# Gate low-rank projection packed into one stationary tile, masked full-height GLA state matmuls, and a finer-grained start-up

A Trainium2 kernel in Tile, reviewed for correctness before it was run.

## The reference

~~~python
import jax, jax.numpy as jnp
from jax import lax
import numpy as np
D_MODEL = 2048
BATCH = 1
SEQ = 256
DEPTH = 1
GLA_WIDTH = D_MODEL // 2
ATT_WIDTH = D_MODEL - GLA_WIDTH
MIX_WIDTH = GLA_WIDTH + ATT_WIDTH
GLA_HEADS = 4
GLA_DV = GLA_WIDTH // GLA_HEADS
GLA_DK = GLA_DV // 2
GLA_QK = GLA_HEADS * GLA_DK
GLA_GATE_RANK = 16
GLA_GATE_TAU = 16.0
GLA_CHUNK = 64
ATT_HD = 128
ATT_HEADS = ATT_WIDTH // ATT_HD
DIL_CONFIGS = ((128, 1), (512, 4), (2048, 16))
ATT_BLOCK = 128
ROPE_THETA = 10000.0
D_FF = 5632
FFN_RESIDUAL_WEIGHT = 0.5
EPS = 1e-6
IN_SIZES = (GLA_QK, GLA_QK, GLA_WIDTH, GLA_GATE_RANK, GLA_WIDTH, ATT_WIDTH, ATT_WIDTH, ATT_WIDTH)
D_IN = sum(IN_SIZES)
kernel_name = "hymba_gla_dilated_macaron_layer"
def rms_norm(x, g):
    xf = x.astype(jnp.float32)
    y = xf * lax.rsqrt(jnp.mean(xf * xf, axis=-1, keepdims=True) + EPS)
    return (y * g.astype(jnp.float32)).astype(x.dtype)
def swiglu(x, w_gate, w_up, w_down):
    return (jax.nn.silu(x @ w_gate) * (x @ w_up)) @ w_down
def rope(x, pos):
    half = x.shape[-1] // 2
    inv_freq = 1.0 / (ROPE_THETA ** (jnp.arange(half, dtype=jnp.float32) / half))
    ang = pos.astype(jnp.float32)[:, None] * inv_freq[None, :]
    cos = jnp.cos(ang)[None, :, None, :]
    sin = jnp.sin(ang)[None, :, None, :]
    xf = x.astype(jnp.float32)
    x1, x2 = xf[..., :half], xf[..., half:]
    out = jnp.concatenate([x1 * cos - x2 * sin, x2 * cos + x1 * sin], axis=-1)
    return out.astype(x.dtype)
def gla_chunked(q, k, v, log_a):
    B, S, H, DK = q.shape
    DV = v.shape[-1]
    C = GLA_CHUNK
    n = S // C
    def chunks(t):
        return t.astype(jnp.float32).reshape(B, n, C, H, t.shape[-1]).transpose(1, 0, 3, 2, 4)
    qc = chunks(q) * (DK ** -0.5)
    kc = chunks(k)
    vc = chunks(v)
    b = jnp.cumsum(chunks(log_a), axis=3)
    b_ref = b[:, :, :, C // 2 - 1:C // 2, :]
    b_last = b[:, :, :, C - 1:, :]
    scores = jnp.einsum('nbhid,nbhjd->nbhij', qc * jnp.exp(b - b_ref), kc * jnp.exp(b_ref - b))
    causal = jnp.tril(jnp.ones((C, C), dtype=bool))
    o_intra = jnp.einsum('nbhij,nbhjv->nbhiv', jnp.where(causal, scores, 0.0), vc)
    q_inter = qc * jnp.exp(b)
    k_state = kc * jnp.exp(b_last - b)
    decay = jnp.exp(b_last[:, :, :, 0, :])
    def step(state, xs):
        q_i, k_i, v_i, d_i = xs
        o = jnp.einsum('bhcd,bhdv->bhcv', q_i, state)
        state = d_i[..., None] * state + jnp.einsum('bhcd,bhcv->bhdv', k_i, v_i)
        return state, o
    state0 = jnp.zeros((B, H, DK, DV), jnp.float32)
    _, o_inter = lax.scan(step, state0, (q_inter, k_state, vc, decay))
    o = o_intra + o_inter
    return o.transpose(1, 0, 3, 2, 4).reshape(B, S, H, DV)
def dilated_branch(q, k, v, window, dilation):
    B, S, H, D = q.shape
    r = dilation
    L = S // r
    steps = window // dilation
    blk = ATT_BLOCK
    nb = -(-L // blk)
    Lp = nb * blk
    def to_blocks(t):
        t = t.reshape(B, L, r, H, D).transpose(0, 2, 1, 3, 4)
        t = jnp.pad(t, ((0, 0), (0, 0), (0, Lp - L), (0, 0), (0, 0)))
        return t.reshape(B, r, nb, blk, H, D)
    qb, kb, vb = to_blocks(q), to_blocks(k), to_blocks(v)
    def with_prev(t):
        prev = jnp.concatenate([jnp.zeros_like(t[:, :, :1]), t[:, :, :-1]], axis=2)
        return jnp.concatenate([prev, t], axis=3)
    kk, vv = with_prev(kb), with_prev(vb)
    s = jnp.einsum('brnqhd,brnkhd->brnhqk', qb.astype(jnp.float32), kk.astype(jnp.float32)) * (D ** -0.5)
    qi = jnp.arange(blk)[:, None] + blk
    kj = jnp.arange(2 * blk)[None, :]
    dist = qi - kj
    band = (dist >= 0) & (dist <= steps)
    first = (jnp.arange(nb) == 0)[:, None, None]
    mask = band[None] & ~(first & (kj < blk)[None])
    s = jnp.where(mask[None, None, :, None, :, :], s, -jnp.inf)
    m = jnp.max(s, axis=-1, keepdims=True)
    p = jnp.exp(s - m)
    l = jnp.sum(p, axis=-1, keepdims=True)
    o = jnp.einsum('brnhqk,brnkhd->brnqhd', p / l, vv.astype(jnp.float32))
    lse = (m + jnp.log(l))[..., 0]
    o = o.reshape(B, r, Lp, H, D)[:, :, :L].transpose(0, 2, 1, 3, 4).reshape(B, S, H, D)
    lse = lse.transpose(0, 1, 2, 4, 3).reshape(B, r, Lp, H)[:, :, :L]
    lse = lse.transpose(0, 2, 1, 3).reshape(B, S, H)
    return o, lse
def dilated_attention(q, k, v):
    outs, lses = [], []
    for window, dilation in DIL_CONFIGS:
        o_i, lse_i = dilated_branch(q, k, v, window, dilation)
        outs.append(o_i)
        lses.append(lse_i)
    w = jax.nn.softmax(jnp.stack(lses, axis=0), axis=0)
    return jnp.sum(w[..., None] * jnp.stack(outs, axis=0), axis=0)
def setup_inputs(seed: int = 0) -> dict:
    key = jax.random.key(seed)
    ks = jax.random.split(key, 20)
    f32 = jnp.float32
    def w(k_, shape, fan_in):
        return jax.random.normal(k_, shape, f32) * (fan_in ** -0.5)
    def gain(k_, n):
        return 1.0 + 0.02 * jax.random.normal(k_, (DEPTH, n), f32)
    return {
        "x": jax.random.normal(ks[0], (BATCH, SEQ, D_MODEL), f32),
        "ffn1_norm": gain(ks[1], D_MODEL),
        "ffn1_w_gate": w(ks[2], (DEPTH, D_MODEL, D_FF), D_MODEL),
        "ffn1_w_up": w(ks[3], (DEPTH, D_MODEL, D_FF), D_MODEL),
        "ffn1_w_down": w(ks[4], (DEPTH, D_FF, D_MODEL), D_FF),
        "mix_norm": gain(ks[5], D_MODEL),
        "w_in": w(ks[6], (DEPTH, D_MODEL, D_IN), D_MODEL),
        "gla_gate_up": w(ks[7], (DEPTH, GLA_GATE_RANK, GLA_QK), GLA_GATE_RANK),
        "gla_gate_bias": 0.1 * jax.random.normal(ks[8], (DEPTH, GLA_QK), f32),
        "gla_out_norm": gain(ks[9], GLA_DV),
        "att_q_norm": gain(ks[10], ATT_HD),
        "att_k_norm": gain(ks[11], ATT_HD),
        "w_out": w(ks[12], (DEPTH, MIX_WIDTH, D_MODEL), MIX_WIDTH),
        "ffn2_norm": gain(ks[13], D_MODEL),
        "ffn2_w_gate": w(ks[14], (DEPTH, D_MODEL, D_FF), D_MODEL),
        "ffn2_w_up": w(ks[15], (DEPTH, D_MODEL, D_FF), D_MODEL),
        "ffn2_w_down": w(ks[16], (DEPTH, D_FF, D_MODEL), D_FF),
    }
def reference(x, ffn1_norm, ffn1_w_gate, ffn1_w_up, ffn1_w_down, mix_norm, w_in,
              gla_gate_up, gla_gate_bias, gla_out_norm, att_q_norm, att_k_norm, w_out,
              ffn2_norm, ffn2_w_gate, ffn2_w_up, ffn2_w_down):
    B, S, _ = x.shape
    pos = jnp.arange(S)
    split_points = list(np.cumsum(IN_SIZES)[:-1])
    for l in range(DEPTH):
        x = x + FFN_RESIDUAL_WEIGHT * swiglu(rms_norm(x, ffn1_norm[l]), ffn1_w_gate[l], ffn1_w_up[l], ffn1_w_down[l])
        h = rms_norm(x, mix_norm[l])
        z = h @ w_in[l]
        q_g, k_g, v_g, g_low, r_g, q_a, k_a, v_a = jnp.split(z, split_points, axis=-1)
        gate_logit = (g_low @ gla_gate_up[l] + gla_gate_bias[l]).astype(jnp.float32)
        log_a = jax.nn.log_sigmoid(gate_logit) / GLA_GATE_TAU
        o_g = gla_chunked(q_g.reshape(B, S, GLA_HEADS, GLA_DK),
                          k_g.reshape(B, S, GLA_HEADS, GLA_DK),
                          v_g.reshape(B, S, GLA_HEADS, GLA_DV),
                          log_a.reshape(B, S, GLA_HEADS, GLA_DK))
        o_g = rms_norm(o_g, gla_out_norm[l]).reshape(B, S, GLA_WIDTH)
        o_g = (o_g * jax.nn.silu(r_g.astype(jnp.float32))).astype(x.dtype)
        qa = rope(rms_norm(q_a.reshape(B, S, ATT_HEADS, ATT_HD), att_q_norm[l]), pos)
        ka = rope(rms_norm(k_a.reshape(B, S, ATT_HEADS, ATT_HD), att_k_norm[l]), pos)
        va = v_a.reshape(B, S, ATT_HEADS, ATT_HD)
        o_a = dilated_attention(qa, ka, va).reshape(B, S, ATT_WIDTH).astype(x.dtype)
        x = x + jnp.concatenate([o_g, o_a], axis=-1) @ w_out[l]
        x = x + FFN_RESIDUAL_WEIGHT * swiglu(rms_norm(x, ffn2_norm[l]), ffn2_w_gate[l], ffn2_w_up[l], ffn2_w_down[l])
    return x
_drawn_inputs = setup_inputs
def setup_inputs(seed=0):
    import zlib
    import numpy as np
    out = dict(_drawn_inputs(seed))
    spreads = {}
    factors = {'ffn1_norm': 5.268,
     'mix_norm': 3.346,
     'gla_gate_bias': 3.629,
     'gla_out_norm': 7.094,
     'att_q_norm': 8.0,
     'att_k_norm': 8.0,
     'ffn2_norm': 7.601}
    for name, (base, spread) in spreads.items():
        noise = np.random.default_rng([zlib.crc32(name.encode()), seed]).standard_normal(out[name].shape)
        drawn = base * np.exp(spread * noise) if base else spread * noise
        out[name] = __import__('jax').numpy.asarray(drawn.astype(out[name].dtype))
    for name, factor in factors.items():
        out[name] = (out[name] * factor).astype(out[name].dtype)
    return out
~~~

## The kernel before

This version passed the check below.

~~~python
import concourse.bass as bass
import concourse.tile as tile
from concourse import mybir
F32 = mybir.dt.float32
F32R = mybir.dt.float32r
U32 = mybir.dt.uint32
AF = mybir.ActivationFunctionType
ALU = mybir.AluOpType
AX = mybir.AxisListType
P = 128
S = 256
D = 2048
FF = 5632
KT = D // P
FT = FF // P
NT = S // P
EPS = 1e-6
WBUF = 4
WARM = 7
GH, GDK, GDV, RANK = 4, 128, 256, 16
AH, HD = 8, 128
C_QG, C_KG, C_VG, C_GL, C_RG, C_QA, C_KA, C_VA = 0, 512, 1024, 2048, 2064, 3088, 4112, 5136
def layer_kernel(tc, x, xT, gains, gla_gate_up, gla_gate_bias, gla_out_norm, att_q_norm, att_k_norm,
                 w_ff1, w_dn1, w_mix, w_low, w_out, w_ff2, w_dn2, c_sq, c_rope, c_mask, out):
    nc = tc.nc
    out = out[0]
    PSUM = bass.MemoryType.PSUM
    from contextlib import ExitStack
    with ExitStack() as es:
        cst = es.enter_context(tc.tile_pool(name="cst", bufs=1))
        wp = es.enter_context(tc.tile_pool(name="wp", bufs=2))
        pacc = es.enter_context(tc.tile_pool(name="pacc", bufs=6, space=PSUM))
        ptp = es.enter_context(tc.tile_pool(name="ptp", bufs=2, space=PSUM))
        def acc_bank():
            return pacc.tile([P, 512], F32, name="acc", tag="acc")
        def t512(name):
            return cst.tile([P, 512], F32, name=name, tag="t512", bufs=4)
        def tp_bank():
            return ptp.tile([P, 512], F32, name="tp", tag="tp")
        xs = cst.tile([P, NT * D + 224], F32, name="xs")[:, :NT * D].rearrange("p (t d) -> p t d", t=NT)
        hh = cst.tile([P, KT, S], F32R, name="hh")
        hl = cst.tile([P, KT, S], F32R, name="hl")
        ident = cst.tile([P, P], F32, name="ident")
        gT = cst.tile([P, 3 * KT], F32, name="gT")
        mhalf = cst.tile([P, 8], F32, name="mhalf")
        ss = cst.tile([P, NT, 4], F32, name="ss")
        ssum = cst.tile([P, NT], F32, name="ssum")
        rt = cst.tile([P, NT], F32, name="rt")
        rq = cst.tile([P, 48], F32, name="rq")[:, :NT]
        junk = cst.tile([P, 512], F32, name="junk")
        nc.vector.memset(mhalf, -0.5)
        warm = t512("warm")
        nc.vector.memset(warm, 0.0)
        wb = tp_bank()
        for _ in range(WARM):
            nc.tensor.matmul(wb[:, :P], lhsT=warm[:, :P], rhs=warm[:, :P], start=True, stop=True)
        nc.scalar.activation(junk[:, 0:8], mhalf, AF.Silu)
        nc.scalar.dma_start(gT, gains)
        nc.gpsimd.dma_start(ident, c_sq[:, 0:P])
        def transpose(dst, src):
            n = src.shape[0]
            nc.tensor.transpose(dst, src, ident[:n, :n])
        def split(dst_h, dst_l, src):
            nc.scalar.activation(dst_h, src, AF.Copy)
            nc.vector.tensor_sub(dst_l, src, dst_h.bitcast(F32))
        def norm_block(t, c, gi):
            b = tp_bank()
            for j in range(4):
                transpose(b[:, j * P:(j + 1) * P], xs[:, t, (4 * c + j) * P:(4 * c + j + 1) * P])
            hf = t512("hf").rearrange("p (j q) -> p j q", j=4)
            g = gT[:, gi * KT + 4 * c:gi * KT + 4 * c + 4].unsqueeze(2).to_broadcast([P, 4, P])
            nc.vector.tensor_mul(hf, b.rearrange("p (j q) -> p j q", j=4), g)
            split(hh[:, 4 * c:4 * c + 4, t * P:(t + 1) * P], hl[:, 4 * c:4 * c + 4, t * P:(t + 1) * P], hf)
        def stat_block(t, c):
            nc.scalar.activation(junk, xs[:, t, c * 512:(c + 1) * 512], AF.Square, accum_out=ss[:, t, c:c + 1])
        def rsqrt(dst, src):
            nc.gpsimd.tensor_tensor(dst, src, mhalf[:, :src.shape[-1]], op=ALU.pow)
        def norm_finish(t):
            nc.vector.tensor_reduce(ssum[:, t:t + 1], ss[:, t, :], axis=AX.X, op=ALU.add)
            nc.vector.tensor_scalar(ssum[:, t:t + 1], ssum[:, t:t + 1], 1.0 / D, EPS, op0=ALU.mult, op1=ALU.add)
            rsqrt(rt[:, t:t + 1], ssum[:, t:t + 1])
        jobs = [(w, i, k) for w in (w_ff1, w_dn1) for i in range(w.shape[0]) for k in range(2)]
        jobs += [(w_mix, i, k) for i in range(3 * KT // 2) for k in range(2)] + ["low"]
        jobs += [(w_mix, i, k) for i in range(3 * KT // 2, 3 * KT) for k in range(2)]
        jobs += [(w, i, k) for w in (w_out, w_ff2, w_dn2) for i in range(w.shape[0]) for k in range(2)]
        AHEAD = 2
        ready = []
        raws = [None]
        started = []
        def wtile(name):
            return wp.tile([P, 2, 512], F32R, name=name, tag=name, bufs=WBUF)
        def prepare():
            if not jobs:
                return
            job = jobs.pop(0)
            if job == "low":
                raw = wp.tile([P, KT, P], F32, name="raw", tag="raw", bufs=3)
                nc.sync.dma_start(raw, w_low.rearrange("p (k f) -> p k f", f=P))
                got = []
                for i in range(2):
                    wh, wl = (wtile(n).rearrange("p j f -> p (j f)").rearrange("p (k f) -> p k f", f=P) for n in ("wh", "wl"))
                    split(wh, wl, raw[:, 8 * i:8 * i + 8, :])
                    got.append((wh, wl))
                ready.extend(got)
                return
            w, i, k = job
            if k == 0:
                raw = raws[0] = wp.tile([P, 2, 2, 512], F32, name="raw", tag="raw", bufs=3)
                flat = raw.rearrange("p k j f -> p (k j f)")
                parts = 1 if started else 4
                started.append(True)
                for c in range(0, 2048, 2048 // parts):
                    nc.sync.dma_start(flat[:, c:c + 2048 // parts], w[i, :, c:c + 2048 // parts])
            wh, wl = wtile("wh"), wtile("wl")
            split(wh, wl, raws[0][:, k])
            ready.append((wh, wl))
        def weights():
            while jobs and len(ready) <= AHEAD:
                prepare()
            return ready.pop(0)
        def alt(a):
            return a.rearrange("p (b a) -> p a b", b=2)
        def halves(a):
            return a.rearrange("p (b a) -> p b a", b=2)
        def products(ps, t, acts, ws, first, last, js=((0, 1),)):
            for jj in js:
                for i, ((ah, al, k), (wh, wl)) in enumerate(zip(acts, ws)):
                    sh = ah[:, k, t * P:(t + 1) * P]
                    sl = al[:, k, t * P:(t + 1) * P]
                    for j in jj:
                        nc.tensor.matmul(ps[j], lhsT=sh, rhs=alt(wh[:, j, :]), start=first and i == 0, stop=False)
                    for j in jj:
                        nc.tensor.matmul(ps[j], lhsT=sh, rhs=alt(wl[:, j, :]), start=False, stop=False)
                    for j in jj:
                        nc.tensor.matmul(ps[j], lhsT=sl, rhs=alt(wh[:, j, :]), start=False, stop=last and i == len(ws) - 1)
        later = []
        def run_later(n):
            for _ in range(min(n, len(later))):
                later.pop(0)()
        def column_pair(acts, evac, span=28, due=None, extra=None, final=False):
            ps = [None] * NT
            n = len(acts)
            total = done = 0
            i = 0
            while i < n:
                if i == due:
                    done += len(later)
                    run_later(len(later))
                if extra and i in extra:
                    extra[i]()
                g = WBUF if final and i == n - WBUF else 1
                ws = [weights() for _ in range(g)]
                for t in range(NT):
                    step = 2 * i + t
                    total = max(total, done + len(later))
                    go = max(-(-total * min(step + 1, span) // span) - done, 0)
                    done += min(go, len(later))
                    run_later(go)
                    if i == 0:
                        ps[t] = [acc_bank(), acc_bank()]
                    last = i + g == n
                    products(ps[t], t, acts[i:i + g], ws, i == 0, last, ((0,), (1,)) if g > 1 else ((0, 1),))
                    if last:
                        evac(t, [b.rearrange("p (a b) -> p b a", b=2) for b in ps[t]])
                i += g
        hacts = [(hh, hl, k) for k in range(KT)]
        def ffn(name, done, extra=None, final=False):
            with tc.tile_pool(name=name, bufs=1, reuse_waits="tile") as fp:
                uh = fp.tile([P, FT, S], F32R, name="uh")
                ul = fp.tile([P, FT, S], F32R, name="ul")
                for b in range(FF // 512):
                    def evac(t, ps, b=b):
                        sg, u = t512("sg"), t512("u")
                        nc.scalar.activation(halves(sg), ps[0], AF.Silu, scale=rt[:, t:t + 1])
                        nc.vector.scalar_tensor_tensor(halves(u), ps[1], rt[:, t:t + 1], halves(sg), op0=ALU.mult, op1=ALU.mult)
                        tb = tp_bank()
                        for j in range(4):
                            transpose(tb[:, j * P:(j + 1) * P], u[:, j * P:(j + 1) * P])
                        split(uh[:, 4 * b:4 * b + 4, t * P:(t + 1) * P], ul[:, 4 * b:4 * b + 4, t * P:(t + 1) * P],
                              tb.rearrange("p (j q) -> p j q", j=4))
                    if b:
                        column_pair(hacts, evac)
                    else:
                        column_pair(hacts, evac, span=16, due=15 if extra else 8, extra=extra)
                for cp in range(2):
                    def evac(t, ps, cp=cp):
                        for j in range(2):
                            c = 2 * cp + j
                            blk = xs[:, t, c * 512:(c + 1) * 512]
                            nc.vector.scalar_tensor_tensor(halves(blk), ps[j], 0.5, halves(blk), op0=ALU.mult, op1=ALU.add)
                            done(t, c, blk)
                    column_pair([(uh, ul, k) for k in range(FT)], evac, final=final and cp == 1)
        xTv = xT.rearrange("(k p) s -> p k s", p=P)
        def first(i):
            xt = t512("xt").rearrange("p (k s) -> p k s", k=2)
            nc.scalar.dma_start(xt, xTv[:, 2 * i:2 * i + 2, :])
            for j in range(2):
                k = 2 * i + j
                g = gT[:, k:k + 1]
                nc.scalar.activation(hh[:, k, :], xt[:, j, :], AF.Copy, scale=g)
                nc.vector.scalar_tensor_tensor(hl[:, k, :], xt[:, j, :], g, hh[:, k, :].bitcast(F32),
                                               op0=ALU.mult, op1=ALU.subtract)
        def load_x(t):
            tc.keep_in_program_order(nc.sync.dma_start(xs[:, t, :], x[t * P:(t + 1) * P, :]))
            for c in range(4):
                later.append(lambda c=c: stat_block(t, c))
            later.append(lambda: norm_finish(t))
        def renorm(t, c, gi):
            later.append(lambda: norm_block(t, c, gi))
            later.append(lambda: stat_block(t, c))
            if c == 3:
                later.append(lambda: norm_finish(t))
        ahead = {2 * i: (lambda i=i: first(i + 2)) for i in range(KT // 2 - 2)}
        ahead.update({9 + 2 * t: (lambda t=t: load_x(t)) for t in range(NT)})
        first(0)
        first(1)
        ffn("ffn1", lambda t, c, blk: renorm(t, c, 1), ahead)
        with tc.tile_pool(name="mix", bufs=1, reuse_waits="tile") as mp:
            oah = mp.tile([P, AH, S], F32R, name="oah")
            oal = mp.tile([P, AH, S], F32R, name="oal")
            tabs = mp.tile([P, 4, NT, P], F32, name="tabs", tag="tabs")
            bm = mp.tile([P, 3 * P], F32, name="bm")
            csq = mp.tile([P, 3, P], F32, name="csq")
            gup = mp.tile([RANK, 512], F32, name="gup")
            gon = mp.tile([P, GDV], F32, name="gon")
            def big(name, dt=F32):
                return mp.tile([P, 2048], dt, name=name, tag="big", bufs=4)
            def small(name):
                return mp.tile([P, 8], F32, name=name, tag="small", bufs=8)
            gq = mp.tile([P, 2 * P], F32, name="gq", tag="sc", bufs=6)
            rope = mp.tile([P, 2 * P], F32, name="rope", tag="sc", bufs=6)
            rv = rope.rearrange("p (t f) -> p t f", t=NT)
            ld = nc.gpsimd.dma_start
            ld(rv, c_rope.rearrange("(t p) f -> p t f", p=P))
            ld(gq[:, 0:P], att_q_norm.unsqueeze(0).to_broadcast([P, HD]))
            ld(gq[:, P:2 * P], att_k_norm.unsqueeze(0).to_broadcast([P, HD]))
            ld(bm[:, 0:P], c_mask[0:P, 0:P])
            ld(bm[:, P:3 * P], c_mask[P:2 * P, :])
            ld(csq, c_sq[:, P:4 * P].rearrange("p (a q) -> p a q", a=3))
            ld(gup, gla_gate_up)
            ld(gon, gla_out_norm.unsqueeze(0).to_broadcast([P, GDV]))
            def rotary_table(i, f):
                for hf in range(2):
                    h0, h1 = hf * 64, 64 - hf * 64
                    for tb, c0, g0, sg in ((0, 0, h0, f), (1, 64, h1, f if hf else -f)):
                        g = gq[:, i * P + g0:i * P + g0 + 64].unsqueeze(1).to_broadcast([P, NT, 64])
                        nc.vector.scalar_tensor_tensor(tabs[:, 2 * i + tb, :, h0:h0 + 64], rv[:, :, c0:c0 + 64], sg, g,
                                                       op0=ALU.mult, op1=ALU.mult)
            def query_scale():
                nc.vector.tensor_scalar(rq, rt, GDK ** -0.5, None, op0=ALU.mult)
            later.append(query_scale)
            later.append(lambda: rotary_table(0, HD ** -0.5))
            later.append(lambda: rotary_table(1, 1.0))
            def head_scale(src, n, w):
                sq, a, rs = small("sq"), small("a"), small("rs")
                for h in range(n):
                    nc.scalar.activation(junk[:, :w], src[:, h * w:(h + 1) * w], AF.Square, accum_out=sq[:, h:h + 1])
                nc.vector.tensor_scalar(a[:, :n], sq[:, :n], 1.0 / w, EPS, op0=ALU.mult, op1=ALU.add)
                rsqrt(rs[:, :n], a[:, :n])
                return rs
            def rotate(i, dst, t, half, xn):
                rs = head_scale(xn, 4, HD)
                m1, m2 = t512("m1"), t512("m2")
                v = lambda a: a.rearrange("p (h d) -> p h d", h=4)
                nc.vector.tensor_mul(v(xn), v(xn), rs[:, :4].unsqueeze(2).to_broadcast([P, 4, HD]))
                A = tabs[:, 2 * i, t, :].unsqueeze(1).to_broadcast([P, 4, HD])
                B = tabs[:, 2 * i + 1, t, :]
                nc.vector.tensor_mul(v(m1), v(xn), A)
                nc.vector.tensor_mul(v(m2)[:, :, 0:64], v(xn)[:, :, 64:128], B[:, 0:64].unsqueeze(1).to_broadcast([P, 4, 64]))
                nc.vector.tensor_mul(v(m2)[:, :, 64:128], v(xn)[:, :, 0:64], B[:, 64:128].unsqueeze(1).to_broadcast([P, 4, 64]))
                nc.vector.tensor_add(m1, m1, m2)
                tb = tp_bank()
                for h in range(4):
                    transpose(tb[:, h * P:(h + 1) * P], m1[:, h * P:(h + 1) * P])
                nc.scalar.activation(dst[:, 4 * half:4 * half + 4, t * P:(t + 1) * P], v(tb), AF.Copy)
            def store(dst, after=None):
                def f(t, ps):
                    for j in range(2):
                        blk = dst[:, t, j * 512:(j + 1) * 512]
                        nc.scalar.activation(halves(blk), ps[j], AF.Copy, scale=rt[:, t:t + 1])
                        if after:
                            later.append(lambda blk=blk, j=j: after(t, j, blk))
                return f
            def tok(a):
                return a.rearrange("p (t f) -> p t f", t=NT)
            xq, qT = big("xq"), big("qT")
            qTv = qT.rearrange("p (h s) -> p h s", h=AH)
            column_pair(hacts, store(tok(xq), lambda t, j, b: rotate(0, qTv, t, j, b)), span=14, due=8)
            xk, kT = big("xk"), big("kT")
            kTv = kT.rearrange("p (h s) -> p h s", h=AH)
            column_pair(hacts, store(tok(xk), lambda t, j, b: rotate(1, kTv, t, j, b)))
            va = big("va")
            vav = tok(va)
            heads = {}
            def scores(h):
                b = tp_bank()
                for t in range(NT):
                    nc.tensor.matmul(b[:, t * P:t * P + (t + 1) * P], lhsT=qTv[:, h, t * P:(t + 1) * P],
                                     rhs=kTv[:, h, :(t + 1) * P], start=True, stop=True)
                sc = mp.tile([P, 3 * P], F32, name="sc", tag="sc", bufs=6)
                nc.vector.tensor_add(sc, b[:, :3 * P], bm)
                nm, l, li = small("nm"), small("l"), small("li")
                for t in range(NT):
                    cols = sc[:, t * P:t * P + (t + 1) * P]
                    nc.vector.reduce_max(nm[:, t:t + 1], cols, axis=AX.X, negate=True)
                    nc.scalar.activation(cols, cols, AF.Exp, bias=nm[:, t:t + 1], accum_out=l[:, t:t + 1])
                nc.vector.reciprocal(li[:, :2], l[:, :2])
                for t in range(NT):
                    cols = sc[:, t * P:t * P + (t + 1) * P]
                    nc.vector.tensor_scalar(cols, cols, li[:, t:t + 1], None, op0=ALU.mult)
                heads[h] = sc
            def values(h):
                sc = heads.pop(h)
                tb = tp_bank()
                for j in range(3):
                    transpose(tb[:, j * P:(j + 1) * P], sc[:, j * P:(j + 1) * P])
                pT = mp.tile([P, 3 * P], F32, name="pT", tag="sc", bufs=6)
                nc.scalar.activation(pT, tb[:, :3 * P], AF.Copy)
                ob = tp_bank()
                v0, v1 = (vav[:, t, h * HD:(h + 1) * HD] for t in range(NT))
                nc.tensor.matmul(ob[:, 0:P], lhsT=v0, rhs=pT[:, 0:P], start=True, stop=True)
                nc.tensor.matmul(ob[:, P:S], lhsT=v0, rhs=pT[:, P:2 * P], start=True, stop=False)
                nc.tensor.matmul(ob[:, P:S], lhsT=v1, rhs=pT[:, 2 * P:3 * P], start=False, stop=True)
                split(oah[:, h, :], oal[:, h, :], ob[:, 0:S])
            column_pair(hacts, store(vav))
            def both(f, h):
                f(h)
                f(h + 1)
            for h in range(0, AH, 2):
                later.append(lambda h=h: both(scores, h))
                if h:
                    later.append(lambda h=h: both(values, h - 2))
            later.append(lambda: both(values, AH - 2))
            def t4k(name):
                return mp.tile([P, NT, 512], F32, name=name, tag=name, bufs=1)
            qg, kg, la, e1, e2, e3 = (t4k(n) for n in ("qg", "kg", "la", "e1", "e2", "e3"))
            dec = mp.tile([P, NT, 8], F32, name="dec")
            def gate_low():
                gb = acc_bank()
                for k in range(KT):
                    if k % 8 == 0:
                        wh, wl = weights()
                    h, l = wh[:, k % 8, :], wl[:, k % 8, :]
                    nc.tensor.matmul(gb[:, :S], lhsT=h, rhs=hh[:, k, :], start=k == 0, stop=False)
                    nc.tensor.matmul(gb[:, :S], lhsT=h, rhs=hl[:, k, :], start=False, stop=False)
                    nc.tensor.matmul(gb[:, :S], lhsT=l, rhs=hh[:, k, :], start=False, stop=k == KT - 1)
                gbias = t512("gbias")
                ld(gbias, gla_gate_bias.unsqueeze(0).to_broadcast([P, 512]))
                gl = mp.tile([RANK, 3 * P], F32, name="gl", tag="sc", bufs=6)
                nc.vector.tensor_copy(gl[:, :S], gb[:RANK, :S])
                for t in range(NT):
                    b = tp_bank()
                    nc.tensor.matmul(b, lhsT=gl[:, t * P:(t + 1) * P], rhs=gup, start=True, stop=True)
                    lg, ab = t512("lg"), t512("ab")
                    nc.vector.scalar_tensor_tensor(lg, b, rt[:, t:t + 1], gbias, op0=ALU.mult, op1=ALU.add)
                    nc.vector.scalar_tensor_tensor(ab, lg, -1.0, lg, op0=ALU.mult, op1=ALU.min)
                    nc.scalar.activation(ab, ab, AF.Exp)
                    nc.scalar.activation(ab, ab, AF.Ln, bias=1.0)
                    nc.vector.scalar_tensor_tensor(la[:, t, :], lg, 0.0, ab, op0=ALU.min, op1=ALU.subtract)
            gate_low()
            def decays(t):
                b = tp_bank()
                for h in range(GH):
                    nc.tensor.matmul(b[:, h * P:(h + 1) * P], lhsT=la[:, t, h * P:(h + 1) * P], rhs=csq[:, 0, :],
                                     start=True, stop=True)
                bt, db = t512("bt"), t512("db")
                nc.scalar.activation(bt, b, AF.Copy)
                v = lambda a: a.rearrange("p (c i) -> p c i", i=64)
                nc.vector.tensor_sub(v(db), v(bt), v(bt)[:, :, 31:32].to_broadcast([P, 8, 64]))
                nc.scalar.activation(e1[:, t, :], db, AF.Exp)
                nc.scalar.activation(e2[:, t, :], db, AF.Exp, scale=-1.0)
                nc.scalar.activation(e3[:, t, :], bt, AF.Exp)
                nc.vector.tensor_copy(dec[:, t, :], v(e3[:, t, :])[:, :, 63])
            def scaled(t):
                for src, dsts in ((qg, (e1, e3)), (kg, (e2,))):
                    tb = tp_bank()
                    for h in range(GH):
                        transpose(tb[:, h * P:(h + 1) * P], src[:, t, h * P:(h + 1) * P])
                    for d in dsts:
                        nc.vector.tensor_mul(d[:, t, :], tb, d[:, t, :])
                b = tp_bank()
                nc.tensor.matmul(b, lhsT=csq[:, 1, :], rhs=la[:, t, :], start=True, stop=True)
                er = t512("er")
                nc.scalar.activation(er, b, AF.Exp)
                nc.vector.tensor_mul(kg[:, t, :], kg[:, t, :], er)
            def evac_qk(t, ps):
                nc.scalar.activation(halves(qg[:, t, :]), ps[0], AF.Copy, scale=rq[:, t:t + 1])
                nc.scalar.activation(halves(kg[:, t, :]), ps[1], AF.Copy, scale=rt[:, t:t + 1])
            column_pair(hacts, evac_qk, span=32)
            vg, on = big("vg"), big("on")
            vgv, onv = tok(vg), tok(on)
            sms = {}
            def intra(t):
                b = tp_bank()
                for h in range(GH):
                    nc.tensor.matmul(b[:, h * P:(h + 1) * P], lhsT=e2[:, t, h * P:(h + 1) * P],
                                     rhs=e1[:, t, h * P:(h + 1) * P], start=True, stop=True)
                if t == 0:
                    sms["both"] = mp.tile([P, NT, 512], F32, name="sm", tag="tabs")
                sm = sms["both"][:, t, :]
                nc.gpsimd.memset(sm, 0.0)
                v = lambda a: a.rearrange("p (h i) -> p h i", h=GH)
                nc.vector.copy_predicated(v(sm), csq[:, 2, :].bitcast(U32).unsqueeze(1).to_broadcast([P, GH, P]), v(b))
                sms[t] = sm
            for f in (decays, scaled, intra):
                for t in range(NT):
                    later.append(lambda f=f, t=t: f(t))
            column_pair(hacts, store(vgv))
            def gla_head(h):
                st = [None]
                bs = [tp_bank(), tp_bank()]
                for c in range(3):
                    rows = slice((c % 2) * 64, (c % 2) * 64 + 64)
                    kv = bs[c // 2][:, (c % 2) * GDV:(c % 2) * GDV + GDV]
                    nc.tensor.matmul(kv, lhsT=kg[rows, c // 2, h * P:(h + 1) * P],
                                     rhs=vgv[rows, c // 2, h * GDV:(h + 1) * GDV], start=True, stop=True)
                    sn = mp.tile([P, 3 * P], F32, name="st", tag="sc", bufs=6)[:, :GDV]
                    if c == 0:
                        nc.vector.tensor_copy(sn, kv)
                    else:
                        nc.vector.scalar_tensor_tensor(sn, st[c], dec[:, c // 2, 2 * h + c % 2:2 * h + c % 2 + 1],
                                                       kv, op0=ALU.mult, op1=ALU.add)
                    st.append(sn)
                b = tp_bank()
                for t in range(NT):
                    for c in (2 * t, 2 * t + 1):
                        q0 = (c % 2) * 64
                        cols = slice(h * P + q0, h * P + q0 + 64)
                        oc = b[q0:q0 + 64, t * GDV:(t + 1) * GDV]
                        nc.tensor.matmul(oc, lhsT=sms[t][:, cols], rhs=vgv[:, t, h * GDV:(h + 1) * GDV],
                                         start=True, stop=c == 0)
                        if c:
                            nc.tensor.matmul(oc, lhsT=e3[:, t, cols], rhs=st[c], start=False, stop=True)
                rs = head_scale(b, NT, GDV)
                nc.vector.tensor_mul(onv[:, :, h * GDV:(h + 1) * GDV], b.rearrange("p (t d) -> p t d", t=NT),
                                     rs[:, :NT].unsqueeze(2).to_broadcast([P, NT, GDV]))
            ogh, ogl = big("ogh", F32R), big("ogl", F32R)
            oghv, oglv = (a.rearrange("p (k s) -> p k s", k=AH) for a in (ogh, ogl))
            def gated(t, j, sg):
                v = lambda a: a.rearrange("p (h d) -> p h d", h=2)
                nc.vector.tensor_mul(v(sg), v(sg), gon.unsqueeze(1).to_broadcast([P, 2, GDV]))
                nc.vector.tensor_mul(sg, sg, onv[:, t, j * 512:(j + 1) * 512])
                tb = tp_bank()
                for i in range(4):
                    transpose(tb[:, i * P:(i + 1) * P], sg[:, i * P:(i + 1) * P])
                split(oghv[:, 4 * j:4 * j + 4, t * P:(t + 1) * P], oglv[:, 4 * j:4 * j + 4, t * P:(t + 1) * P],
                      tb.rearrange("p (j q) -> p j q", j=4))
            def evac_r(t, ps):
                for j in range(2):
                    sg = t512("sg")
                    nc.scalar.activation(halves(sg), ps[j], AF.Silu, scale=rt[:, t:t + 1])
                    later.append(lambda j=j, sg=sg: gated(t, j, sg))
            for h in range(GH):
                later.append(lambda h=h: gla_head(h))
            column_pair(hacts, evac_r)
            oacts = [(oah, oal, k) for k in range(8)] + [(oghv, oglv, k) for k in range(8)]
            for cp in range(2):
                def evac(t, ps, cp=cp):
                    for j in range(2):
                        c = 2 * cp + j
                        blk = xs[:, t, c * 512:(c + 1) * 512]
                        nc.vector.tensor_add(halves(blk), halves(blk), ps[j])
                        renorm(t, c, 2)
                column_pair(oacts, evac, span=4, due=8 if cp == 0 else None)
        def done2(t, c, blk):
            eng = nc.scalar if c % 2 else nc.sync
            eng.dma_start(out[t * P:(t + 1) * P, c * 512:(c + 1) * 512], blk)
        ffn("ffn2", done2, final=True)
def _pairs(*ws):
    import numpy as np
    a = np.stack(ws)
    n, k, f = a.shape
    nb = f * n // 1024
    if n == 1:
        a = a[0].reshape(k // 256, 2, P, nb, 2, 512).transpose(3, 0, 2, 1, 4, 5)
    else:
        a = a.reshape(2, k // 256, 2, P, nb, 512).transpose(4, 1, 3, 2, 0, 5)
    return a.reshape(nb * (k // 256), P, 2048)
def _layout(i):
    import numpy as np
    i = {n: np.asarray(a) for n, a in i.items()}
    x, w_in, w_out = i["x"][0], i["w_in"][0], i["w_out"][0]
    cols = (C_QA, C_KA, C_VA, C_QG, C_VG, C_RG)
    return {
        "x": x,
        "xT": x.T,
        "gains": np.concatenate([i[n][0].reshape(KT, P).T for n in ("ffn1_norm", "mix_norm", "ffn2_norm")], axis=1),
        **{n: i[n][0] for n in ("gla_gate_up", "gla_gate_bias", "gla_out_norm", "att_q_norm", "att_k_norm")},
        "w_ff1": _pairs(i["ffn1_w_gate"][0], i["ffn1_w_up"][0]),
        "w_dn1": _pairs(i["ffn1_w_down"][0]),
        "w_mix": np.concatenate([_pairs(w_in[:, c:c + 1024]) for c in cols]),
        "w_low": w_in[:, C_GL:C_GL + P].reshape(KT, P, P).transpose(1, 0, 2).reshape(P, KT * P),
        "w_out": _pairs(np.concatenate([w_out[1024:], w_out[:1024]])),
        "w_ff2": _pairs(i["ffn2_w_gate"][0], i["ffn2_w_up"][0]),
        "w_dn2": _pairs(i["ffn2_w_down"][0]),
    }
def _constants():
    import numpy as np
    i = np.arange(P)
    same = (i[:, None] // 64) == (i[None, :] // 64)
    tri = same & (i[:, None] <= i[None, :])
    rev = same & (i[:, None] > i[None, :])
    sq = np.concatenate([np.eye(P), tri / 16.0, rev / 16.0, tri], axis=1).astype(np.float32)
    inv = (1.0 / (np.float32(10000.0) ** (np.arange(64, dtype=np.float32) / np.float32(64)))).astype(np.float32)
    ang = np.arange(S, dtype=np.float32)[:, None] * inv[None, :]
    rope = np.concatenate([np.cos(ang), np.sin(ang)], axis=1).astype(np.float32)
    d = np.arange(S)[:, None] - np.arange(S)[None, :]
    cnt = ((d >= 0) & (d <= 128)).astype(int) + ((d >= 0) & (d % 4 == 0)) + ((d >= 0) & (d % 16 == 0))
    mask = np.where(cnt > 0, np.log(np.maximum(cnt, 1)), -1e30).astype(np.float32)
    return {"c_sq": sq, "c_rope": rope, "c_mask": mask}
def kernel(**inputs):
    import numpy as _np
    import concourse.bacc as _bacc
    import concourse.tile as _tile
    from concourse import mybir as _mybir
    from concourse.bass_utils import run_bass_kernel_spmd as _run
    nc = _bacc.Bacc("TRN2", target_bir_lowering=False, num_devices=1)
    arrays, args = {}, []
    for name, a in {**_layout(inputs), **_constants()}.items():
        a = _np.ascontiguousarray(a)
        arrays[f"in_{name}_dram"] = a
        args.append(nc.dram_tensor(f"in_{name}_dram", a.shape, _mybir.dt.from_np(a.dtype), kind="ExternalInput").ap())
    args.append(nc.dram_tensor("out_0_dram", (1, S, D), _mybir.dt.float32, kind="ExternalOutput").ap())
    with _tile.TileContext(nc, schedule_with_timeline_sim=True) as tc:
        layer_kernel(tc, *args)
    r = _run(nc, [arrays], core_ids=[0])
    return r.results[0]["out_0_dram"]
~~~

## The change

The low-rank gate projection puts the high and low halves of its 16 weight columns into one zeroed 128-column tile, at columns 0-15 and 64-79. Two matmuls per k-tile then replace three, and a duplicated `gup` adds the halves back together. The GLA state update drops its 64-row matmuls: `k_state` is masked per chunk with a 0/1 column of `csq`, so each matmul contracts over all 128 partitions. At start-up, more warm-up matmuls, an early first weight preparation and smaller first DMAs and splits let the first real matmuls begin sooner.

~~~diff
--- before.py
+++ after.py
@@ -15,9 +15,9 @@
 FT = FF // P
 NT = S // P
 EPS = 1e-6
 WBUF = 4
-WARM = 7
+WARM = 10
 GH, GDK, GDV, RANK = 4, 128, 256, 16
 AH, HD = 8, 128
 C_QG, C_KG, C_VG, C_GL, C_RG, C_QA, C_KA, C_VA = 0, 512, 1024, 2048, 2064, 3088, 4112, 5136
 def layer_kernel(tc, x, xT, gains, gla_gate_up, gla_gate_bias, gla_out_norm, att_q_norm, att_k_norm,
@@ -97,11 +97,12 @@
                 raw = wp.tile([P, KT, P], F32, name="raw", tag="raw", bufs=3)
                 nc.sync.dma_start(raw, w_low.rearrange("p (k f) -> p k f", f=P))
                 got = []
                 for i in range(2):
-                    wh, wl = (wtile(n).rearrange("p j f -> p (j f)").rearrange("p (k f) -> p k f", f=P) for n in ("wh", "wl"))
-                    split(wh, wl, raw[:, 8 * i:8 * i + 8, :])
-                    got.append((wh, wl))
+                    w = wtile("wh").rearrange("p j f -> p (j f)").rearrange("p (k f) -> p k f", f=P)
+                    nc.gpsimd.memset(w.bitcast(F32), 0.0)
+                    split(w[:, :, 0:RANK], w[:, :, 64:64 + RANK], raw[:, 8 * i:8 * i + 8, 0:RANK])
+                    got.append(w)
                 ready.extend(got)
                 return
             w, i, k = job
             if k == 0:
@@ -111,11 +112,18 @@
                 started.append(True)
                 for c in range(0, 2048, 2048 // parts):
                     nc.sync.dma_start(flat[:, c:c + 2048 // parts], w[i, :, c:c + 2048 // parts])
             wh, wl = wtile("wh"), wtile("wl")
-            split(wh, wl, raws[0][:, k])
+            if len(started) < 3:
+                started.append(True)
+                for j in range(2):
+                    split(wh[:, j], wl[:, j], raws[0][:, k, j])
+            else:
+                split(wh, wl, raws[0][:, k])
             ready.append((wh, wl))
-        def weights():
+        def weights(early=False):
+            if early:
+                return prepare()
             while jobs and len(ready) <= AHEAD:
                 prepare()
             return ready.pop(0)
         def alt(a):
@@ -192,9 +200,13 @@
                     column_pair([(uh, ul, k) for k in range(FT)], evac, final=final and cp == 1)
         xTv = xT.rearrange("(k p) s -> p k s", p=P)
         def first(i):
             xt = t512("xt").rearrange("p (k s) -> p k s", k=2)
-            nc.scalar.dma_start(xt, xTv[:, 2 * i:2 * i + 2, :])
+            if i == 0:
+                for j in range(2):
+                    nc.scalar.dma_start(xt[:, j, :], xTv[:, j, :])
+            else:
+                nc.scalar.dma_start(xt, xTv[:, 2 * i:2 * i + 2, :])
             for j in range(2):
                 k = 2 * i + j
                 g = gT[:, k:k + 1]
                 nc.scalar.activation(hh[:, k, :], xt[:, j, :], AF.Copy, scale=g)
@@ -212,17 +224,18 @@
                 later.append(lambda: norm_finish(t))
         ahead = {2 * i: (lambda i=i: first(i + 2)) for i in range(KT // 2 - 2)}
         ahead.update({9 + 2 * t: (lambda t=t: load_x(t)) for t in range(NT)})
         first(0)
+        weights(True)
         first(1)
         ffn("ffn1", lambda t, c, blk: renorm(t, c, 1), ahead)
         with tc.tile_pool(name="mix", bufs=1, reuse_waits="tile") as mp:
             oah = mp.tile([P, AH, S], F32R, name="oah")
             oal = mp.tile([P, AH, S], F32R, name="oal")
             tabs = mp.tile([P, 4, NT, P], F32, name="tabs", tag="tabs")
             bm = mp.tile([P, 3 * P], F32, name="bm")
             csq = mp.tile([P, 3, P], F32, name="csq")
-            gup = mp.tile([RANK, 512], F32, name="gup")
+            gup = mp.tile([64 + RANK, 512], F32, name="gup")
             gon = mp.tile([P, GDV], F32, name="gon")
             def big(name, dt=F32):
                 return mp.tile([P, 2048], dt, name=name, tag="big", bufs=4)
             def small(name):
@@ -236,9 +249,11 @@
             ld(gq[:, P:2 * P], att_k_norm.unsqueeze(0).to_broadcast([P, HD]))
             ld(bm[:, 0:P], c_mask[0:P, 0:P])
             ld(bm[:, P:3 * P], c_mask[P:2 * P, :])
             ld(csq, c_sq[:, P:4 * P].rearrange("p (a q) -> p a q", a=3))
-            ld(gup, gla_gate_up)
+            nc.gpsimd.memset(gup, 0.0)
+            for r in (0, 64):
+                ld(gup[r:r + RANK, :], gla_gate_up)
             ld(gon, gla_out_norm.unsqueeze(0).to_broadcast([P, GDV]))
             def rotary_table(i, f):
                 for hf in range(2):
                     h0, h1 = hf * 64, 64 - hf * 64
@@ -338,17 +353,15 @@
             def gate_low():
                 gb = acc_bank()
                 for k in range(KT):
                     if k % 8 == 0:
-                        wh, wl = weights()
-                    h, l = wh[:, k % 8, :], wl[:, k % 8, :]
-                    nc.tensor.matmul(gb[:, :S], lhsT=h, rhs=hh[:, k, :], start=k == 0, stop=False)
-                    nc.tensor.matmul(gb[:, :S], lhsT=h, rhs=hl[:, k, :], start=False, stop=False)
-                    nc.tensor.matmul(gb[:, :S], lhsT=l, rhs=hh[:, k, :], start=False, stop=k == KT - 1)
+                        w = weights()
+                    nc.tensor.matmul(gb[:, :S], lhsT=w[:, k % 8, :], rhs=hh[:, k, :], start=k == 0, stop=False)
+                    nc.tensor.matmul(gb[:, :S], lhsT=w[:, k % 8, :], rhs=hl[:, k, :], start=False, stop=k == KT - 1)
                 gbias = t512("gbias")
                 ld(gbias, gla_gate_bias.unsqueeze(0).to_broadcast([P, 512]))
-                gl = mp.tile([RANK, 3 * P], F32, name="gl", tag="sc", bufs=6)
-                nc.vector.tensor_copy(gl[:, :S], gb[:RANK, :S])
+                gl = mp.tile([64 + RANK, 3 * P], F32, name="gl", tag="sc", bufs=6)
+                nc.vector.tensor_copy(gl[:, :S], gb[:64 + RANK, :S])
                 for t in range(NT):
                     b = tp_bank()
                     nc.tensor.matmul(b, lhsT=gl[:, t * P:(t + 1) * P], rhs=gup, start=True, stop=True)
                     lg, ab = t512("lg"), t512("ab")
@@ -370,8 +383,9 @@
                 nc.scalar.activation(e1[:, t, :], db, AF.Exp)
                 nc.scalar.activation(e2[:, t, :], db, AF.Exp, scale=-1.0)
                 nc.scalar.activation(e3[:, t, :], bt, AF.Exp)
                 nc.vector.tensor_copy(dec[:, t, :], v(e3[:, t, :])[:, :, 63])
+            kz = {}
             def scaled(t):
                 for src, dsts in ((qg, (e1, e3)), (kg, (e2,))):
                     tb = tp_bank()
                     for h in range(GH):
@@ -381,9 +395,12 @@
                 b = tp_bank()
                 nc.tensor.matmul(b, lhsT=csq[:, 1, :], rhs=la[:, t, :], start=True, stop=True)
                 er = t512("er")
                 nc.scalar.activation(er, b, AF.Exp)
-                nc.vector.tensor_mul(kg[:, t, :], kg[:, t, :], er)
+                for c in (2 * t, 2 * t + 1)[:2 - t]:
+                    one = csq[:, 2, 63 + 64 * (c % 2):64 + 64 * (c % 2)]
+                    kz[c] = la[:, 0, :] if c == 0 else kg[:, t, :]
+                    nc.vector.scalar_tensor_tensor(kz[c], kg[:, t, :], one, er, op0=ALU.mult, op1=ALU.mult)
             def evac_qk(t, ps):
                 nc.scalar.activation(halves(qg[:, t, :]), ps[0], AF.Copy, scale=rq[:, t:t + 1])
                 nc.scalar.activation(halves(kg[:, t, :]), ps[1], AF.Copy, scale=rt[:, t:t + 1])
             column_pair(hacts, evac_qk, span=32)
@@ -409,12 +426,11 @@
             def gla_head(h):
                 st = [None]
                 bs = [tp_bank(), tp_bank()]
                 for c in range(3):
-                    rows = slice((c % 2) * 64, (c % 2) * 64 + 64)
                     kv = bs[c // 2][:, (c % 2) * GDV:(c % 2) * GDV + GDV]
-                    nc.tensor.matmul(kv, lhsT=kg[rows, c // 2, h * P:(h + 1) * P],
-                                     rhs=vgv[rows, c // 2, h * GDV:(h + 1) * GDV], start=True, stop=True)
+                    nc.tensor.matmul(kv, lhsT=kz[c][:, h * P:(h + 1) * P],
+                                     rhs=vgv[:, c // 2, h * GDV:(h + 1) * GDV], start=True, stop=True)
                     sn = mp.tile([P, 3 * P], F32, name="st", tag="sc", bufs=6)[:, :GDV]
                     if c == 0:
                         nc.vector.tensor_copy(sn, kv)
                     else:
~~~

## The check

The check is the build for the chip, then a run in the instruction-level simulator with its race detector on. The run must end, and the outputs must be finite and agree with the reference within bounds. The ways it can end:

A. it passes
B. a data race: two accesses to the same memory (SBUF, PSUM or DRAM) that nothing orders, a PSUM bank conflict among them
C. a semaphore race: a wait that different increments can meet, or an increment or clear that is not ordered with a wait and can change what the wait sees
D. deadlock or hang: instructions wait on each other for ever, whether the build finds the cycle, the simulator stops, or the run times out
E. NaN or inf turns up in an output or on the way
F. wrong values: finite, but they differ from the reference by more than the check allows
G. a read of memory that was never written or still holds another tile's data, or an access out of bounds
H. the build refuses the kernel: no space, an operand or instruction that the hardware rules do not allow, or a check of the builder such as low-precision accumulation
I. the chip stops the program with an error

## The review, before the run

**Packed gate weights.** `nc.gpsimd.memset(w.bitcast(F32), 0.0)` writes all 8×128 columns. ScalarE then writes 0-15, and VectorE writes 64-79 after reading 0-15. All of these go through one tile, so Tile orders WAW and RAW, and no column is read unwritten.

Rows 0-15 of `gb` are h·(hh+hl) and rows 64-79 are l·(hh+hl); the other rows are zero. `gl` copies 80 rows from partition 0. `gup` is zeroed over 80 rows and then loaded at 0 and 64, so the K=80 product is (h+l)(hh+hl)·up. That is the old sum plus the small l·hl term. The accumulation group opens at k=0 and closes on the second matmul at k=15.

**Weight slots.** `low` now takes two `wh` tiles and no `wl`. In steady state, `weights()` for item n prepares n+2, which reuses the slot of n-2.
- At n=46 it prepares low0 and low1, which reuse the slots of 44 and 45. Both have all their matmuls already emitted.
- Inside `gate_low`, the two following preparations reuse the `wh` slots of 46 and 47, also already emitted.
- The next preparation reuses low0's slot, after its eight k-tiles.

Every slot wait points backwards in program order, and the new Pool memset does not change that. The ready order (tuples, then two bare tiles, then tuples) matches its consumers.

**Early preparation.** `started` goes 0→1→2 on job 0 (four DMA parts) and →3 on job 1. Job 2 takes the ordinary path. `wh[:, j]` and `raws[0][:, k, j]` are both [128,512]. `ready` holds one item before the first `column_pair`, which tops it up to three. Order is unchanged.

**Mask columns.** `csq[:, 2, :]` is the block triangle. Column 63 is 1 on rows 0-63 only, and column 127 on rows 64-127 only. That gives chunk 0/2 and chunk 1 the right masks, as exact 1.0 and 0.0.

**Reuse of `la` and `kg`.** The c=0 result overwrites `la[:, 0, :]`. Its readers are `decays(0)` and the `csq[:, 1, :]` matmul in `scaled(0)`, both emitted earlier. `later` is FIFO: decays 0, 1, then scaled 0, 1. `decays(1)` reads only `la[:, 1]`.

For t=0, c=0 reads `kg[:, 0]` before c=1 masks it in place. The k transposes come earlier in `scaled`. For t=1, `[:2 - t]` leaves only c=2; chunk 3's state is never used. `kz` is filled before any `gla_head` closure runs.

**State matmuls.** Masked rows contribute 0 × finite `vgv`. `er` is exp of a non-positive sum, so no NaN arises. c=0 and c=1 share `bs[0]` in disjoint columns. Each is a single `start=True` matmul; by the PSUM page of the Trainium skill, a later start clears bits and not data.

**Other places found safe.**
- `xt` is filled by two DMAs into disjoint halves, and each reader waits on its own half.
- Ten warm-up matmuls overwrite one bank, from a zeroed tile.
- `gup` and `gl` grow only in partitions, so SBUF bytes per partition are unchanged.
- The `gup` memset and its two DMAs are ordered as overlapping writes. Its wait for the old FFN memory is on earlier matmuls only.
- VectorE operands in the changed instructions all start at partition 0.

**Least trusted.** The memset writes float32 into bytes that a float32r matmul later reads. Every other float32r operand here is written by an instruction with float32r output. Zero is the same value in both formats, so the numbers hold. Only a builder rule about the producer's dtype could object, and none is shown. A second-order doubt is the scheduler placing the Pool memset among the `pow` operations, but its waits point backwards.

A 0.78, B 0.03, C 0.01, D 0.03, E 0.01, F 0.03, G 0.02, H 0.08, I 0.01

Forecast: A.

## The result

The version passed the check. It also gave the right result on a Trainium2 chip.

## Which parts matter

Each of these was run through the same check:

- the change without its part at lines 196 to 216 (from `nc.scalar.dma_start(xt, xTv[:, 2 * i:2 * i + 2, :])`) of the kernel before: passed the check
- the change without its part at lines 385 to 416 (from `nc.vector.tensor_mul(kg[:, t, :], kg[:, t, :], er)`) of the kernel before: passed the check

## Why

The full version passed the check and was right on the chip. It also passed with the `first`/early-preparation area left out, and with the `kz` masking and state-matmul area left out. So neither area was needed for the pass or repaired a fault elsewhere. The gate packing, its zeroing memset and the duplicated `gup` lie outside both areas and passed in every run. No failing run is shown, so each slip named below is reasoned from the code and was not run.

**Gate packing.** `nc.gpsimd.memset(w.bitcast(F32), 0.0)` covers the whole tile before `split` writes columns 0-15 and 64-79. The overlaps lie in one tile, so Tile orders the three writers and the matmuls that read. All 128 stationary columns are defined, so rows 0-79 of `gb` are defined for `gb[:64 + RANK, :S]`.

`gup` is zeroed over 80 rows and loaded at rows 0 and 64. The K=80 matmul therefore adds the two halves, and rows 16-63 contribute zero times zero. Without either memset, bytes that its tile had not written would enter a matmul. For the weight tile those bytes would still belong to an earlier tile of tag `wh`, and the simulator refuses such a read. For `gup` they would be an earlier tile's bytes or never-written ones, which the simulator fills with NaN. With the second `ld` at any row below 64, the low half would have been dropped or misplaced.

**Weight slots.** With items counted from the start of the mix weights, three 16-item column pairs precede the gate. `weights()` for item 46 prepares both low tiles, which take the `wh` slots of items 44 and 45. The matmuls on those items are already emitted.

`gate_low` then calls `weights()` twice, and those calls take the `wh` slots of 46 and 47. The slot of the first low tile is next wanted by the following column pair, after all of `gate_low`. Each of these holders precedes its waiter in code order, so these slot waits form no cycle. A longer `AHEAD` or a smaller `WBUF` would change this count.

**Masked states.** `one = csq[:, 2, 63 + 64 * (c % 2):64 + 64 * (c % 2)]` picks column 63 or 127 of the block triangle. Those columns are exactly 1 on rows 0-63 or 64-127 and 0 elsewhere. Column 62 would have lost row 63, and `csq[:, 0, ...]` would have scaled by 1/16.

At t=0 the loop takes c=0 first, which reads whole `kg[:, 0, :]` and writes `la[:, 0, :]`. Only then does c=1 mask `kg` in place. The opposite order would have left chunk 0 with zeros.

`la[:, 0, :]` is free to take the result. Its readers are `decays(0)` and the `csq[:, 1, :]` matmul. The first is emitted earlier because `later` is first in, first out, and the second precedes the write inside `scaled(0)`. At t=1, `[:2 - t]` leaves c=2 alone, and `gla_head` reads `kz` only in its `for c in range(3)` loop. The masked rows multiply finite `vgv` by zero, so the longer contraction adds nothing.

**Start-up.** `started` grows to two entries on job 0 and three on job 1, so only the first weight block is split in halves. The early `prepare` appends one item, and the next `weights()` tops `ready` up to three in the same order. The two `xt` DMAs fill disjoint halves, and each half's readers depend on its own transfer.

**Not settled.** The evidence does not show how wide the numerical margin is, or how the gate packing behaves apart from the other parts. It says nothing about speed.

## On a chip

A simulator pass is a result in a model, and leaves open whether the chip treats a tile zeroed as float32 and then read as float32r in the same way. The stated chip result closes that for this version, but the number of runs is not given. By the PSUM page of the Trainium skill, the `has_written` bits persist between kernels. The gate group is safe from that because its first matmul carries `start=k == 0`.

## The review in hindsight

The forecast was right. Two steps decided it. One was the slot count ("At n=46 it prepares low0 and low1, which reuse the slots of 44 and 45"), which shows that the `wh` slot waits around the gate point backwards. The other was the order inside `scaled`, where "c=0 reads `kg[:, 0]` before c=1 masks it in place".

The place named as least trusted, float32 zeros under a float32r matmul, was left open with 0.08 on H. It was present in every run shown, and every one built and passed.

One claim went further than the code shows: that the `gup` memset's wait for the old FFN memory "is on earlier matmuls only". The placement of `gup` and the accessors it must wait for are not visible. What the argument needed was only that all of them come earlier in program order, and the closing of the `ffn` pool before `mix` opens supports that.

## What to carry to other kernels

When a matmul is padded with zeros to a fuller shape, check that every padded row or column is written before it is read, and that the other operand is finite there. When a result is written over a buffer that looks finished, list that buffer's remaining readers in emission order, and check in-place updates inside the same loop. When one tag gets a different number of tiles than before, recount which earlier tile each new one displaces and whether its last reader is already emitted.
